# A change to a kernel

A Trainium2 kernel in raw Bass. Each change is traced through the code before it is run; then its result is given, and at the end why.

## The inputs

From the reference program:

~~~python
D_MODEL = 1024
BATCH = 1
SEQ = 128
DEPTH = 1
DEC_BATCH = 1
DEC_SEQ = 256
PAST_LEN = 128
GRID_W = 64
HEAD_DIM = 64
ATTN_HEADS = 8
KV_HEADS = 2
GQA_GROUP = ATTN_HEADS // KV_HEADS
ATTN_WIDTH = ATTN_HEADS * HEAD_DIM
KV_WIDTH = KV_HEADS * HEAD_DIM
ATTN_IN = ATTN_WIDTH + 2 * KV_WIDTH
ATTN_SCALE = HEAD_DIM ** -0.5
Q_BLOCK = 128
ROPE_THETA = 10000.0
ROPE_HALF = HEAD_DIM // 2
ROPE_FREQS = ROPE_HALF // 2
RWKV_HEAD = 64
RWKV_HEADS = 8
RWKV_WIDTH = RWKV_HEADS * RWKV_HEAD
DECAY_RANK = 64
ICLR_RANK = 64
GATE_RANK = 128
RWKV_SIZES = (RWKV_WIDTH, RWKV_WIDTH, RWKV_WIDTH, DECAY_RANK, DECAY_RANK, ICLR_RANK, ICLR_RANK, GATE_RANK)
RWKV_IN = 3 * RWKV_WIDTH + 2 * DECAY_RANK + 2 * ICLR_RANK + GATE_RANK
D_IN = ATTN_IN + RWKV_IN
MIX_WIDTH = ATTN_WIDTH + RWKV_WIDTH
DECAY_SCALE = 0.606531
GN_EPS = 64e-5
N_EXPERTS = 64
TOP_K = 6
N_GROUPS = 8
TOPK_GROUPS = 4
EXPERT_FF = 256
SHARED_FF = 256
ROUTED_SCALE = 2.5
EPS = 1e-6
f32 = jnp.float32
~~~

The reference program's inputs, by name, type and shape:

~~~text
x_prompt: float32 [1, 128, 1024]
x_sample: float32 [1, 256, 1024]
c: float32 [1, 1024]
cache_k: float32 [1, 1, 128, 2, 64]
cache_v: float32 [1, 1, 128, 2, 64]
state_rwkv: float32 [1, 1, 2, 8, 64, 64]
c_ctx: float32 [1024]
w_ada: float32 [1, 1024, 6144]
b_ada: float32 [1, 6144]
g_pre_mix: float32 [1, 1024]
g_post_mix: float32 [1, 1024]
g_pre_ffn: float32 [1, 1024]
g_post_ffn: float32 [1, 1024]
w_in: float32 [1, 1024, 2688]
w_out: float32 [1, 1024, 1024]
q_gain: float32 [1, 64]
k_gain: float32 [1, 64]
mu_prev: float32 [1, 1920]
mu_next: float32 [1, 1920]
decay_w0: float32 [1, 2, 512]
decay_w2: float32 [1, 2, 64, 512]
iclr_a0: float32 [1, 2, 512]
iclr_a2: float32 [1, 2, 64, 512]
gate_g2: float32 [1, 128, 512]
k_k: float32 [1, 512]
k_a: float32 [1, 512]
r_k: float32 [1, 8, 64]
lnx_g: float32 [1, 512]
lnx_b: float32 [1, 512]
router_w: float32 [1, 1024, 64]
router_b: float32 [1, 64]
expert_wg: float32 [1, 64, 1024, 256]
expert_wu: float32 [1, 64, 1024, 256]
expert_wd: float32 [1, 64, 256, 1024]
shared_wg: float32 [1, 1024, 256]
shared_wu: float32 [1, 1024, 256]
shared_wd: float32 [1, 256, 1024]
~~~

## The kernel

This version passes the check below. Parts that the changes do not touch are left out, as marked.

~~~python
from contextlib import ExitStack
import numpy as np
import concourse.bass as bass
from concourse import mybir
F32 = mybir.dt.float32
I32 = mybir.dt.int32
U32 = mybir.dt.uint32
ALU = mybir.AluOpType
ACT = mybir.ActivationFunctionType
AX = mybir.AxisListType
P = 128
D = 1024
KC = D // P
TT = 3
T = TT * P
# ... lines 16 to 23 left out
E_N = 64
TOP_K = 6
# ... lines 26 to 28 left out
N_STATIC, N_SINGLE = 4, 12
N_PAIR = (E_N - N_SINGLE) // 2
N_UNIT = N_SINGLE + N_PAIR
OVER = P * N_UNIT
N_LIST = OVER + T * E_N
NSLOT = 5
def unit_order():
# ... lines 36 to 45 left out
    out, at = [], 0
# ... lines 47 to 50 left out
UNITS = unit_order()
LOADS = [(n, r) for n, (_, ranks, _) in enumerate(UNITS) for r in ranks]
STEPS = [("S", 0), ("S", 1), ("S", 2)] + [("E", m) for m in range(N_UNIT)]
N_STEP = len(STEPS)
STEP_OF = {m: n for n, (kind, m) in enumerate(STEPS) if kind == "E"}
S_LAST = STEPS.index(("S", 2))
PARTS = (slice(0, 640), slice(640, D))
DV, PV = PARTS
# ... lines 59 to 64 left out
def offsets(parts):
    out, at = {}, 0
# ... lines 67 to 70 left out
OFF_C, N_C = offsets(CONSTS)
OFF_E, N_E = offsets(EARLY)
def constant_arrays():
# ... lines 74 to 116 left out
    hs = np.zeros((P, 9, 18))
# ... lines 118 to 136 left out
def turn_read(key):
    kind, i = key
# ... lines 139 to 151 left out
BLOCKS = ((0, 1, 2), (0, 2, 1))
BANK = {("L", 0): 2, ("LT", 0): 4, ("MT", 0): 0, ("RB", 0): 6, ("RK", 0): 2,
# ... lines 154 to 159 left out
def program(nc, A, O):
    ctx = ExitStack()
    with ctx:
# ... lines 163 to 165 left out
        def sem(name):
            if name not in names:
                names[name] = ctx.enter_context(nc.semaphore(name))
            return names[name]
        ps = ctx.enter_context(nc.psum_tensor("ps", [P, 8, 512], F32))
        const = sb("const", N_C)
# ... lines 172 to 174 left out
        adarow = sb("adarow", 2 * 1024)
# ... lines 176 to 183 left out
        def ar(at, n):
            return arena[:, at:at + n]
        def sm(at, n=1):
            return small[:, at:at + n]
        w2d, w2a, g2 = (early[:, N_E + 512 * i:N_E + 512 * i + 512] for i in range(3))
        res = early[:, 0:3 * D].rearrange("p (t n) -> p t n", t=TT)
# ... lines 190 to 199 left out
        LT = [ar(2048 + 1024 * d, 1024).rearrange("p (u t) -> p u t", u=8) for d in range(2)]
        Y = [ar(4096 + 1024 * d, 512).rearrange("p (j h t) -> p j h t", j=4, h=2) for d in range(2)]
        MT = [ar(6144 + 1024 * d, 1024).rearrange("p (u t) -> p u t", u=8) for d in range(2)]
        RB = [ar(8192 + 1024 * d, 1024).rearrange("p (u t) -> p u t", u=8) for d in range(2)]
        RK = [ar(10240 + 1024 * d, 1024).rearrange("p (u t) -> p u t", u=8) for d in range(2)]
# ... lines 205 to 216 left out
        NRING = 6
# ... lines 218 to 233 left out
        woA = [ar(at, D) for at in (20528, 16944, R4 + 7296, R4 + 8320)]
        woR = [ar(at, D) for at in (R4, R4 + D, R4 + 2 * D, R4 + 5760)]
# ... lines 236 to 240 left out
        gbon = adarow[:, 0:1536].rearrange("p (t n) -> p t n", t=TT)
# ... lines 242 to 255 left out
        zero = sm(684).to_broadcast([P, P])
        mod_d = nc.dram_tensor("mod_scratch", [2, 6 * D], F32).ap()
        h2_d = nc.dram_tensor("h2_scratch", [T, D], F32).ap()
        slot_at = [21552, 6144, 0, 12288, 27696]
        slot13 = [ar(s, 4096) for s in slot_at]
        slotd = [ar(s + 4096, 2048) for s in slot_at]
# ... lines 262 to 265 left out
        xg = [adarow[:, 0:D], adarow[:, D:2 * D], ar(37936, D), ar(40368, D)]
        xgT = [ar(18480 + D * i, D).rearrange("p (c t) -> p c t", c=KC) for i in range(2)]
        yb = [ar(20528, D), modrow[:, 0:D]]
        fscr = ar(12288, D)
        ysh = ar(R4, 3072).rearrange("p (t n) -> p t n", t=TT)
# ... lines 271 to 274 left out
        lists = ar(43040, 4 * N_UNIT).bitcast(I32).rearrange("p (u w) -> p u w", w=4)
        slist = ar(41816, 4 * N_STATIC).bitcast(I32).rearrange("p (u w) -> p u w", w=4)
        olist = ar(39600, 768).bitcast(I32).rearrange("p (b e w) -> p b e w", b=3, e=E_N)
        def te(at):
            return ar(at, 192).rearrange("p (t e) -> p t e", t=TT)
        oht = ar(39600, 384).rearrange("p (k e) -> p k e", k=TOP_K)
# ... lines 281 to 286 left out
        p1 = ar(41112, TT * N_STATIC).rearrange("p (t s) -> p t s", t=TT)
        tcnt = ar(41124, N_STATIC)
# ... lines 289 to 294 left out
        flagc = ar(41840, 1)
        flagi = ar(41841, 1)[0:1, :].bitcast(I32)
        ix = ar(41844, 4).bitcast(I32)
        sel = ar(41872, 1152).rearrange("p (t k e) -> p t k e", t=TT, k=TOP_K)
        onehot = [ar(41872 + P * i, P) for i in range(9)] + [ar(39600 + P * i, P) for i in range(3)]
        iota1, iota = sm(300, P), sm(428, E_N)
# ... lines 301 to 308 stand in the diff
            return early[0:parts, 3072 + at:3072 + at + n]
        ranks_c = rk(0, 66)
# ... lines 311 to 316 stand in the diff
        list_d = nc.dram_tensor("slot_lists", [N_LIST, 4], I32).ap()
        def cc(at, n=1):
            return col[:, at:at + n]
        def lanes(ap):
            return ap.unsqueeze(1).unsqueeze(1).to_broadcast([P, 2, 4, ap.shape[1]])
        def unit_list(m):
            return slist[:, m, :] if m < N_STATIC else lists[:, UNITS[m][0], :]
# ... lines 324 to 331 left out
        def _(sp):
            sp.dma_start(sm(16, 16), A["cvec"]).then_inc(sem("d_cvec"), 16)
            def ada(k):
                if k >= KC:
                    sp.wait_ge(sem("ada_in"), k - 2)
                elif k >= NRING:
                    sp.wait_ge(sem("ada_in"), k - NRING + 1)
                sp.dma_start(ring[k], A["w_ada"][k]).then_inc(sem(f"d_big{k % NRING}"), 16)
# ... lines 340 to 347 left out
            sp.dma_start(const[:, :], A["c_main"]).then_inc(sem("d_const"), 16)
# ... lines 349 to 361 left out
            for g in range(2):
                sp.dma_start(adarow[:, g * 1024:(g + 1) * 1024], A["adarows"][g]).then_inc(sem("d_rows"), 16)
# ... lines 364 to 370 left out
            sp.wait_ge(sem("zero"), 3)
# ... lines 372 to 376 left out
            for t in range(TT):
                sp.dma_start(res[:, t, :], A["x"][t * P:(t + 1) * P, :]).then_inc(sem("d_mb"), 16)
            for i, n in enumerate(("lnx_g", "lnx_b")):
                sp.dma_start(lnx[:, i, :], A[n].partition_broadcast(P)).then_inc(sem("d_early"), 16)
# ... lines 381 to 385 left out
            sp.dma_start(rbias, A["router_b"].partition_broadcast(P)).then_inc(sem("d_route"), 16)
# ... lines 387 to 400 left out
            for a, sec in enumerate((2, 4, 3)):
                for s in range(2):
                    sp.dma_start(MB[:, a, s, :], mod_d[s, sec * D:(sec + 1) * D].partition_broadcast(P)
                                 ).then_inc(sem("d_mb"), 16)
            sp.dma_start(slot13[4], A["shared13"]).then_inc(sem("d_shared"), 16)
            sp.dma_start(slotd[4], A["shared_wd"]).then_inc(sem("d_shared"), 16)
            def load_13(j, e):
                k = j % NSLOT
                if j >= NSLOT:
                    sp.wait_ge(sem("gu_ps"), STEP_OF[LOADS[j - NSLOT][0]] + 1)
                sp.dma_start(slot13[k], A["w13"][e]).then_inc(sem(f"d_w13{k}"), 16)
            def load_d(j, e):
                k = j % NSLOT
                if j >= NSLOT:
                    sp.wait_ge(sem("dn_ps"), STEP_OF[LOADS[j - NSLOT][0]] + 1)
                sp.dma_start(slotd[k], A["wd"][e]).then_inc(sem(f"d_wd{k}"), 16)
            def load_expert(j, e):
                load_13(j, e)
                load_d(j, e)
# ... lines 420 to 423 left out
                sp.dma_start(h2_d[t * P:(t + 1) * P, :], h2[:, t, :]).then_inc(sem("d_h2"), 16)
            load_expert(2, 2)
            sp.wait_ge(sem("gu_ps"), S_LAST + 1)
            sp.wait_ge(sem("d_h2"), 48)
            load_expert(3, 3)
            sp.wait_ge(sem("rank"), 6)
# ... lines 430 to 446 stand in the diff
                sp.wait_ge(sem("dn_ps"), N_STEP)
                for b in range(3):
                    with sp.Fori(0, E_N) as e:
                        sp.dma_start(slot13[0], A["w13"][e]).then_inc(sem("d_ov"), 16)
# ... lines 451 to 457 stand in the diff
                for hf in range(2):
                    n = slice(hf * TOP_K * D // 2, (hf + 1) * TOP_K * D // 2)
                    sp.dma_start(yk[t][:, n], src[:, n]).then_inc(sem(f"d_big{2 * t + hf}"), 16)
            for t in range(TT):
                for i, n in enumerate(PARTS):
                    sp.wait_ge(sem("fin"), 2 * t + i + 1)
                    sp.dma_start(O["y"][t * P:(t + 1) * P, n], res[:, t, n]).then_inc(sem("d_out"), 16)
            sp.wait_ge(sem("d_out"), 16 * 12)
        @block.gpsimd
        def _(pool):
            pool.memset(sm(684), 0.0).then_inc(sem("zero"), 1)
            pool.memset(csil.rearrange("p c m -> p (c m)"), 0.0).then_inc(sem("csil"), 1)
            def store_mod(g):
                pool.wait_ge(sem("mod_ev"), g)
                for i in range(4):
                    n = 4 * g + i
                    pool.dma_start(mod_d[:, n * 512:(n + 1) * 512],
# ... lines 475 to 515 left out
            for d in range(2):
                pool.memset(SD[d], 0.0).then_inc(sem("zero"), 1)
            pool.wait_ge(sem("mod_st"), 128)
            pool.dma_start(list_d, A["c_list"]).then_inc(sem("d_list"), 16)
# ... lines 520 to 534 left out
            for b in range(3):
                pool.memset(xg[b], 0.0).then_inc(sem("zero"), 1)
            pool.wait_ge(sem("zero"), 6)
            pool.wait_ge(sem("d_h2"), 48)
            pool.wait_ge(sem("slist"), 2)
            last_token, last_row = T - 1, T * TOP_K - 1
            def gather(n):
                if n >= 4:
                    pool.wait_ge(sem("xt2"), n - 3)
                pool.indirect_dma_start(out=xg[n % 4], out_offset=None, in_=h2_d,
                                        in_offset=bass.IndirectOffsetOnAxis(ap=unit_list(n)[:, 1:2], axis=0),
                                        bounds_check=last_token, oob_is_err=False).then_inc(sem(f"d_xg{n % 4}"), 16)
            def scatter(n):
                pool.wait_ge(sem("yv"), STEP_OF[n] + 1)
                pool.wait_ge(sem("ya"), STEP_OF[n] + 1)
                pool.indirect_dma_start(out=yk_d,
                                        out_offset=bass.IndirectOffsetOnAxis(ap=unit_list(n)[:, 0:1], axis=0),
                                        in_=yb[n % 2], in_offset=None, bounds_check=last_row,
                                        oob_is_err=False).then_inc(sem(f"d_sc{n % 2}"), 16)
            gather(0)
            gather(1)
            gather(2)
            pool.wait_ge(sem("d_list"), 16)
            for t in range(TT):
                pool.wait_ge(sem("route"), 4 + t)
                for k in range(t * TOP_K, (t + 1) * TOP_K):
                    pool.indirect_dma_start(out=list_d,
                                            out_offset=bass.IndirectOffsetOnAxis(ap=desti[:, k:k + 1], axis=0),
                                            in_=rec[:, k, :], in_offset=None, bounds_check=N_LIST - 1,
                                            oob_is_err=False).then_inc(sem("d_list"), 16)
# ... lines 565 to 586 stand in the diff
                        pool.tensor_copy(ix, olist[:, b, bass.ds(e, 1), :].rearrange("p e w -> p (e w)")
                                         ).then_inc(sem("over"), 1)
                        pool.wait_ge(sem("d_h2"), 48)
                        pool.wait_ge(sem("over"), n * 11 + 1)
                        pool.sem_inc(sem("go"), 1)
                        pool.indirect_dma_start(out=xg[0], out_offset=None, in_=h2_d,
                                                in_offset=bass.IndirectOffsetOnAxis(ap=ix[:, 1:2], axis=0),
                                                bounds_check=last_token, oob_is_err=False).then_inc(sem("d_ovx"), 16)
                        pool.wait_ge(sem("d_list"), 16 * (TT * TOP_K + 2))
                        pool.wait_ge(sem("over"), n * 11 + 10)
                        pool.sem_inc(sem("go"), 1)
                        pool.indirect_dma_start(out=yk_d, out_offset=bass.IndirectOffsetOnAxis(ap=ix[:, 0:1], axis=0),
                                                in_=yb[0], in_offset=None, bounds_check=last_row,
                                                oob_is_err=False).then_inc(sem("d_ovx"), 16)
                        pool.wait_ge(sem("d_ovx"), (n + 1) * 32)
                        pool.sem_inc(sem("over"), 1)
            pool.sem_inc(sem("scat"), 1)
        @block.scalar
        def _(act):
            n_own = [0]
            def own(ins):
                n_own[0] += 1
                ins.then_inc(sem("act_own"), 1)
                act.wait_ge(sem("act_own"), n_own[0])
# ... lines 611 to 621 left out
            act.activation(rstd, ss, ACT.Sqrt, scale=1.0 / D, bias=cst("eps")).then_inc(sem("ss"), 1)
            act.wait_ge(sem("moda"), 3)
            for t in range(TT):
                act.wait_ge(sem("xt_ps"), 2 * t + 2)
                for c in range(4, 8):
                    ins = act.activation(hT[:, c, t * P:(t + 1) * P], ps[:, 3 + 2 * t, (c - 4) * P:(c - 3) * P],
                                         ACT.Identity, scale=Acol[:, min(t, 1), c:c + 1],
                                         bias=mcol[:, 0, min(t, 1), c:c + 1])
                ins.then_inc(sem("ht_act"), 1)
            def z(i):
                act.wait_ge(sem("z_ps"), i + 1)
                b = ps[:, TURN_BANK["z", i], 0:T]
                if i < I_W - 1:
                    ins = act.activation(raw[:, i, :], b, ACT.Copy)
                elif i < I_W:
                    ins = act.activation(vown.rearrange("p a t -> p (a t)"), b, ACT.Copy)
# ... lines 638 to 645 left out
                else:
                    j = Z_ORDER[z_place(i)[2]]
                    ins = act.activation(zs[:, j, :], b, ACT.Copy, scale=c1[:, j:j + 1])
                ins.then_inc(sem("z_act"), 1)
            def norm_root(bank, n):
                act.wait_ge(sem("nrm"), n)
                act.activation(rs18, ps[0:18, bank, 0:T], ACT.Sqrt, scale=cst("nscale")[0:18, :],
                               bias=cst("nbias")[0:18, :]).then_inc(sem("nrm"), 1)
            def exponents(n):
# ... lines 655 to 658 left out
                for e, i in enumerate(heads):
                    at = i // 2 * P if n < 2 else 0
                    o = e * nk * P
                    act.activation(Pb[:, o:o + nk * P], ps[:, 1 + i % 2, at:at + nk * P], ACT.Exp,
                                   bias=nmx[:, e:e + 1], accum_out=rsum[:, e:e + 1]).then_inc(sem("ex"), 1)
            def probs_t(n):
# ... lines 665 to 667 left out
                act.activation(PTb[:, 0:512], ps[:, 3, :], ACT.Copy).then_inc(sem("pt_ev"), 1)
                if n >= 2:
                    act.activation(PTb[:, 512:768], ps[:, 4, 0:256], ACT.Copy).then_inc(sem("pt_ev"), 1)
            def decays(dj):
                act.wait_ge(sem("cs"), dj + 1)
                act.activation(Ebuf[:, dj], Ibuf[:, dj], ACT.Exp, scale=-DECAY_SCALE)
                act.activation(Ibuf[:, dj], Ibuf[:, dj], ACT.Exp, scale=DECAY_SCALE).then_inc(sem("ei"), 1)
# ... lines 675 to 691 left out
            act.activation(kown, ps[:, 2, 0:P], ACT.Copy).then_inc(sem("kown"), 1)
            act.activation(kall[:, P:2 * P], ps[:, 2, P:2 * P], ACT.Copy).then_inc(sem("kown"), 1)
# ... lines 694 to 697 left out
            for kv in range(2):
                act.wait_ge(sem("dup_ps"), kv + 1)
                act.activation(kdup[:, kv, :], ps[:, 3 + kv, :], ACT.Copy).then_inc(sem("kown"), 1)
# ... lines 701 to 725 left out
            for j in range(4):
                act.activation(sqB[:, j, :], zs[:, 4 + j, :], ACT.Square, scale=cc(C_KK + j)).then_inc(sem("sq"), 1)
# ... lines 728 to 761 left out
            for p in range(3):
                for d in range(2):
                    for par in range(2):
                        act.wait_ge(sem("lt_ps"), 4 * p + 2 * d + par + 1)
                        act.activation(LT[d][:, 4 * par:4 * par + 4, :].rearrange("p u t -> p (u t)"),
                                       ps[:, BANK["LT", d] + par, :], ACT.Copy).then_inc(sem("lt_ev"), 1)
                    for par in range(2):
                        act.wait_ge(sem("rk_ps"), 4 * p + 2 * d + par + 1)
                        act.activation(RK[d][:, 4 * par:4 * par + 4, :].rearrange("p u t -> p (u t)"),
                                       ps[:, BANK["RK", d] + par, :], ACT.Copy).then_inc(sem("rk_ev"), 1)
                for l in range(len(LEVELS) + 1):
# ... lines 773 to 781 left out
                    if p < 2 and l < 4:
# ... lines 783 to 786 left out
                        act.activation(bktok[d][:, 4 * h:4 * h + 4, :].rearrange("p a t -> p (a t)"),
                                       ps[:, 2 + l % 2, :], ACT.Copy).then_inc(sem("bk_ev"), 1)
# ... lines 789 to 794 left out
                for k in range(2):
                    for d in range(2):
                        h = d if k == 0 else 1 - d
                        act.wait_ge(sem("w_ps"), 4 * p + 2 * k + d + 1)
                        act.activation(Ws[d][:, :, h, :], ps[:, 6 + d, :].rearrange("p (j h v) -> p j h v", j=4, h=2)[:, :, h, :],
                                       ACT.Copy, scale=-1.0).then_inc(sem("w_ev"), 1)
# ... lines 801 to 807 left out
            for t in range(TT):
                act.wait_ge(sem("rw_ps"), t + 1)
                act.activation(rwT[:, :, t * P:(t + 1) * P], ps[:, 6 + t % 2, :].rearrange("p (a t) -> p a t", a=4),
                               ACT.Copy).then_inc(sem("rw_ev"), 1)
            def y_first(t):
# ... lines 813 to 819 left out
                act.activation(ry[:, t:t + 1], ssy[:, t:t + 1], ACT.Sqrt, scale=1.0 / D, bias=cst("eps")
                               ).then_inc(sem("yrt"), 1)
            def y_second(t):
                act.wait_ge(sem("x1"), t + 1)
                if t:
                    act.wait_ge(sem("xsq"), t)
                act.activation(h2[:, t, :], res[:, t, :], ACT.Square, accum_out=ssx[:, t:t + 1]).then_inc(sem("xsq"), 1)
                act.wait_ge(sem("xsq"), t + 1)
                act.activation(rx[:, t:t + 1], ssx[:, t:t + 1], ACT.Sqrt, scale=1.0 / D, bias=cst("eps")
                               ).then_inc(sem("xrt"), 1)
            def h2_t(t):
                for hf in range(2):
                    act.wait_ge(sem("ht2_ps"), 2 * t + hf + 1)
                    act.activation(h2T[:, 4 * hf:4 * hf + 4, t * P:(t + 1) * P],
                                   ps[:, 6 + hf, :].rearrange("p (c t) -> p c t", c=4), ACT.Copy
# ... lines 835 to 852 left out
            def tokens_t(m):
                act.wait_ge(sem("xt2"), m + 1)
                if m >= 2:
                    act.wait_ge(sem("gu_ps"), STEP_OF[m - 2] + 1)
                act.activation(xgT[m % 2][:, 4:8, :].rearrange("p c t -> p (c t)"), ps[:, 1, :], ACT.Copy
                               ).then_inc(sem("xta"), 1)
            def out_half(n):
                kind, m = STEPS[n]
                act.wait_ge(sem("dn_ps"), n + 1)
                if kind == "S":
                    act.activation(ysh[:, m, 512:1024], ps[:, 6, :], ACT.Copy).then_inc(sem("ya"), 1)
                    return
                if m >= 2:
                    act.wait_ge(sem(f"d_sc{m % 2}"), 16 * (m // 2))
                act.activation(yb[m % 2][:, 512:1024], ps[:, 6, :], ACT.Copy,
                               scale=unit_list(m)[:, 2:3].bitcast(F32)).then_inc(sem("ya"), 1)
            def hidden_t(n):
                act.wait_ge(sem("at2"), n + 1)
                if n >= 2:
                    act.wait_ge(sem("dn_ps"), n - 1)
                act.activation(hidT[n % 2].rearrange("p c t -> p (c t)"), ps[:, 4, 0:2 * P], ACT.Copy
# ... lines 874 to 878 left out
            out_half(0)
            for n in range(2, N_STEP):
                kind, m = STEPS[n]
                if n == N_STEP - 1:
                    out_half(n - 1)
                silu(n)
                if n + 1 < N_STEP:
                    tokens_t(STEPS[n + 1][1])
                if n < N_STEP - 1:
# ... lines 888 to 893 stand in the diff
                for b in range(3):
                    with act.Fori(0, E_N) as e:
                        n = e + b * E_N
                        act.wait_ge(sem("over"), n * 11 + 2)
                        act.activation(xgT[0].rearrange("p c t -> p (c t)"),
                                       ps[:, 0:2, :].rearrange("p a n -> p (a n)"), ACT.Copy).then_inc(sem("over"), 1)
                        act.wait_ge(sem("over"), n * 11 + 4)
                        act.activation(sgl[0], ps[:, 2, 0:FF], ACT.Silu).then_inc(sem("over"), 1)
                        act.wait_ge(sem("over"), n * 11 + 7)
                        act.activation(hidT[0].rearrange("p c t -> p (c t)"), ps[:, 4, 0:2 * P], ACT.Copy
                                       ).then_inc(sem("over"), 1)
                        act.wait_ge(sem("over"), n * 11 + 9)
# ... lines 906 to 912 stand in the diff
                act.wait_ge(sem("xsq"), TT + 2 * t + 1)
                own(act.activation(bst[:, t:t + 1], sst[:, t:t + 1], ACT.Identity, scale=1.0 / D, bias=cst("eps")))
                act.wait_ge(sem("moe"), t + 1)
                act.activation(fscr[:, DV], ysh[:, t, DV], ACT.Square, accum_out=ssx[:, t:t + 1]
                               ).then_inc(sem("xsq"), 1)
                act.wait_ge(sem("xsq"), TT + 2 * t + 2)
                act.activation(rx[:, t:t + 1], ssx[:, t:t + 1], ACT.Sqrt, scale=1.0 / D, bias=bst[:, t:t + 1]
                               ).then_inc(sem("xrt"), 1)
        @block.vector
        def _(dve):
            n_own = [0]
            def own(ins):
                n_own[0] += 1
                ins.then_inc(sem("dve_own"), 1)
                dve.wait_ge(sem("dve_own"), n_own[0])
            told = {}
            def tell(ins, name):
                told[name] = told.get(name, 0) + 1
                ins.then_inc(sem(name), 1)
                dve.wait_ge(sem(name), told[name])
            def mod(g):
# ... lines 934 to 936 left out
                b = adarow[:, (g - 1) * 1024:(g - 1) * 1024 + 512]
                m = adarow[:, (g - 1) * 1024 + 512:g * 1024]
# ... lines 939 to 943 left out
                tell(dve.tensor_tensor(out, out, m, ALU.mult), "mod_ev")
            dve.wait_ge(sem("ss"), 4)
            own(dve.reciprocal(rstd, rstd))
            for t in range(TT):
                tell(dve.tensor_scalar(xin[:, t, :], xin[:, t, :], rstd[:, t:t + 1], None, ALU.mult), "xn")
# ... lines 949 to 953 left out
            tell(dve.tensor_tensor(mod_a, ps[:, 0, :], ada_a, ALU.add), "moda")
# ... lines 955 to 970 left out
            def shift(i):
# ... lines 972 to 975 left out
                for m, off in ((C_MP, -1), (C_MN, 1)):
                    for lo, hi in ((0, P), (P, T)):
# ... lines 978 to 981 left out
                        if (m, lo) == (C_MN, P):
                            tell(ins, "z_dve")
# ... lines 984 to 1070 left out
            dve.wait_ge(sem("zero"), 1)
# ... lines 1072 to 1254 left out
            dve.wait_ge(sem("d_mb"), 144)
# ... lines 1256 to 1277 left out
            def tokens_t(m):
                dve.wait_ge(sem("xt2"), m + 1)
                if m >= 2:
                    dve.wait_ge(sem("gu_ps"), STEP_OF[m - 2] + 1)
                dve.tensor_copy(xgT[m % 2][:, 0:4, :].rearrange("p c t -> p (c t)"), ps[:, 0, :]
                                ).then_inc(sem("xtv"), 1)
            def out_half(n):
                kind, m = STEPS[n]
                dve.wait_ge(sem("dn_ps"), n + 1)
                if kind == "S":
                    dve.tensor_copy(ysh[:, m, 0:512], ps[:, 5, :]).then_inc(sem("yv"), 1)
                    return
                if m >= 2:
                    dve.wait_ge(sem(f"d_sc{m % 2}"), 16 * (m // 2))
                dve.tensor_scalar(yb[m % 2][:, 0:512], ps[:, 5, :], unit_list(m)[:, 2:3].bitcast(F32), None,
                                  ALU.mult).then_inc(sem("yv"), 1)
# ... lines 1294 to 1319 left out
            own(dve.memset(em[:, :, TOP_K:8], -1e30))
# ... lines 1321 to 1335 left out
            dve.tensor_copy(vals[:, :, :, 2], gate[:, :, 0:N_STATIC])
            own(dve.tensor_tensor(vals[:, :, :, 0], q[:, :, 0:N_STATIC], wide(tok6, N_STATIC), ALU.add))
# ... lines 1338 to 1340 left out
            own(dve.scalar_tensor_tensor(out=p1, in0=pos[:, :, 0:N_STATIC], scalar=1.0, in1=emask[:, :, 0:N_STATIC],
                                         op0=ALU.add, op1=ALU.mult))
            for s in range(N_STATIC):
                for t in range(TT):
                    ins = dve.tensor_scalar(onehot[TT * s + t], iota1, p1[:, t, s:s + 1], None, ALU.is_equal)
# ... lines 1346 to 1348 left out
            made = ps[:, 1, 0:4 * N_STATIC].rearrange("p (s w) -> p s w", w=4)
            own(dve.tensor_scalar(tcnt, made[:, :, 3], -float(BIG), float(BIG), ALU.mult, ALU.add))
# ... lines 1351 to 1360 left out
            own(dve.tensor_scalar(base, ps[:, 0, 320:384], N_SINGLE + N_PAIR - 0.5, float(64 * N_UNIT - N_PAIR),
# ... lines 1362 to 1364 left out
            dve.tensor_scalar(place, iota[0:E_N, :], rcol, None, ALU.is_equal).then_inc(sem("rank"), 1)
            own(dve.tensor_scalar(cap, cap, 128.0, None, ALU.add))
            own(dve.tensor_tensor(pdif, pos, rep(cap, TT), ALU.subtract))
            own(dve.scalar_tensor_tensor(out=pmain, in0=pos, scalar=float(N_UNIT), in1=rep(base, TT),
                                         op0=ALU.mult, op1=ALU.add))
            own(dve.scalar_tensor_tensor(out=pover, in0=pdif, scalar=float(E_N), in1=rep(iota, TT),
                                         op0=ALU.mult, op1=ALU.add))
            own(dve.tensor_scalar(pdif, pdif, -0.5, None, ALU.is_gt))
            own(dve.scalar_tensor_tensor(out=pover, in0=pover, scalar=float(OVER), in1=pmain,
# ... lines 1374 to 1376 left out
            def by_choice(t, v):
                own(dve.tensor_tensor(oht, sel[:, t], rep(v[:, t, :], TOP_K), ALU.mult))
            gk = rec[:, :, 2].bitcast(F32).rearrange("p (t k) -> p t k", t=TT)
            def choices(t):
                own(dve.tensor_tensor(sel[:, t], rep(q[:, t, :], TOP_K), wide(kplace[:, t, :], E_N), ALU.is_equal))
# ... lines 1382 to 1385 left out
                dve.tensor_copy(desti[:, t * TOP_K:(t + 1) * TOP_K], dest[:, t, :]).then_inc(sem("route"), 1)
# ... lines 1387 to 1389 left out
            out_half(0)
# ... lines 1391 to 1393 left out
            for n in range(2, N_STEP):
                kind, m = STEPS[n]
                if n == N_STEP - 1:
                    out_half(n - 1)
                hidden(n)
                if n + 1 < N_STEP:
# ... lines 1400 to 1410 stand in the diff
                for b in range(3):
                    with dve.Fori(0, E_N) as e:
                        n = e + b * E_N
                        dve.wait_ge(sem("over"), n * 11 + 5)
                        dve.tensor_tensor(hid[0], sgl[0], ps[:, 2, FF:2 * FF], ALU.mult).then_inc(sem("over"), 1)
# ... lines 1416 to 1438 stand in the diff
            ident = cst("ident")
            def mm(out, lhsT, rhs, start=True, stop=True):
                return pe.matmul(out, lhsT, rhs, start=start, stop=stop, skip_group_check=True)
            def tr(out, in_, n=P):
                return pe.transpose(out, in_, ident[0:n, 0:n])
            def ada(k):
# ... lines 1445 to 1447 left out
                pe.wait_ge(sem(f"d_big{k % NRING}"), 16 * (k // NRING + 1))
# ... lines 1449 to 1462 left out
            def z(i):
                b = turn(("z", i))
                if I_LORA <= i < I_K:
# ... lines 1466 to 1469 left out
                    r = slice(64 * d, 64 * d + 64)
# ... lines 1471 to 1493 left out
            halves = (slice(0, 64), slice(64, P))
# ... lines 1495 to 1518 left out
            def scores(n):
# ... lines 1520 to 1523 left out
                for i in heads:
                    h, at = 4 * kv + i, i // 2 * P if n < 2 else 0
# ... lines 1526 to 1528 left out
            def probs_t(n):
# ... lines 1530 to 1533 left out
                for kt in range(nk):
                    for e in range(len(heads)):
                        at = kt * 256 + e * P
# ... lines 1537 to 1663 left out
            values_t(2)
            z(36)
            pe.wait_ge(sem("pm"), 9)
            pe.wait_ge(sem("prep"), 4)
            pe.wait_ge(sem("vt_ev"), 2 * TT)
            def products(p, d, kind):
# ... lines 1670 to 1687 stand in the diff
                if p:
                    pe.wait_ge(sem("o_ev"), 2 * p)
                else:
                    pe.wait_ge(sem("pm"), 10)
                    pe.wait_ge(sem("prep"), 5)
                products(p, 0, "MT")
# ... lines 1694 to 1699 left out
                products(p, 1, "L")
# ... lines 1701 to 1709 left out
                for l in range(len(LEVELS) + 1):
                    for d in range(2):
# ... lines 1712 to 1716 left out
                        if l == len(LEVELS):
                            continue
# ... lines 1719 to 1724 left out
                        for j in range(4):
                            for h, par in ((0, 0), (1, 1), (0, 1), (1, 0)):
                                xs = X[d][halves[h], 2 * j + par, :].rearrange("p (n a s) -> p n a s", a=2, s=s)[:, :, d, :]
                                ins = mm(ps[halves[par], BANK["HZ", d] + h, 32 * j:32 * j + 32],
                                         LT[d][halves[h], 4 * par + j, halves[h]], xs)
                        ins.then_inc(sem("h_ps"), 1)
                    if l == len(LEVELS):
                        continue
# ... lines 1733 to 1738 left out
                    for d in range(2):
                        pe.wait_ge(sem("h_ev"), 10 * p + 2 * l + d + 1)
                        pe.wait_ge(sem("t_ev"), 12 * p + 2 * l + d + 1)
                        for j in range(4):
                            for par, h in ((0, 0), (1, 1), (0, 1), (1, 0)):
                                ins = mm(ps[halves[h], BANK["HZ", d] + par, 32 * j:32 * j + 32],
                                         Y[d][halves[par], j, h, :], Hs[d][halves[par], h, j, :])
                        ins.then_inc(sem("zz_ps"), 1)
                    if p < 2 and l < 4:
# ... lines 1748 to 1754 left out
                        m, at = (bM, kM)[h], BLOCKS[d][p] * P
                        for j in range(4):
                            ins = tr(ps[:, 2 + l % 2, j * P:(j + 1) * P], m[:, 4 * d + j, at:at + P])
# ... lines 1758 to 1774 left out
                    pe.wait_ge(sem("sp"), 2)
                if p == 2:
                    pe.wait_ge(sem("s_ev"), 4)
                for d in range(2):
                    blk = BLOCKS[d][p]
                    first = [True, True]
                    for j in range(4):
                        for h in range(2):
                            ts = slice(blk * P + 64 * h, blk * P + 64 * h + 64)
# ... lines 1784 to 1815 left out
                for d in range(2):
                    blk = BLOCKS[d][p]
                    ts = slice(blk * P, (blk + 1) * P)
# ... lines 1819 to 1947 left out
            def up_step(n):
                kind, m = STEPS[n]
# ... lines 1950 to 1954 left out
                _, ranks, at = UNITS[m]
                pe.wait_ge(sem("xtv"), m + 1)
                pe.wait_ge(sem("xta"), m + 1)
                for j in at:
                    pe.wait_ge(sem(f"d_w13{j % NSLOT}"), 16 * (j // NSLOT + 1))
                if len(ranks) == 1:
                    up(2 + n % 2, xgT[m % 2], s13(at[0] % NSLOT), "gu_ps")
                    return
                for c in range(KC):
                    for i in range(2):
                        r = slice(64 * i, 64 * i + 64)
                        ins = mm(ps[r, 2 + n % 2, :], xgT[m % 2][:, c, r], s13(at[i] % NSLOT)[:, c, :],
# ... lines 1967 to 1973 left out
            def down_step(n):
                kind, m = STEPS[n]
                pe.wait_ge(sem("hta"), n + 1)
                if n:
                    pe.wait_ge(sem("yv"), n)
                    pe.wait_ge(sem("ya"), n)
                if kind == "S":
                    down(5, hidT[n % 2], sd(4), "dn_ps")
                    return
                _, ranks, at = UNITS[m]
                for j in at:
                    pe.wait_ge(sem(f"d_wd{j % NSLOT}"), 16 * (j // NSLOT + 1))
                if len(ranks) == 1:
                    down(5, hidT[n % 2], sd(at[0] % NSLOT), "dn_ps")
                    return
                for hf in range(2):
                    for c in range(2):
                        for i in range(2):
                            r = slice(64 * i, 64 * i + 64)
                            ins = mm(ps[r, 5 + hf, :], hidT[n % 2][:, c, r],
                                     sd(at[i] % NSLOT)[:, c, hf * 512:(hf + 1) * 512], c == 0, c == 1)
                ins.then_inc(sem("dn_ps"), 1)
# ... lines 1996 to 2004 left out
            for n in range(2, N_STEP):
                kind, m = STEPS[n]
                if n == N_STEP - 1:
                    down_step(n - 1)
                up_step(n)
                if n + 1 < N_STEP:
                    tokens_t(STEPS[n + 1][1])
                if n < N_STEP - 1:
# ... lines 2013 to 2017 left out
            down_step(N_STEP - 1)
            pe.wait_ge(sem("route"), 9)
            flag = pe.value_load(flagi[0:1, 0:1], min_val=0, max_val=1)
            with pe.If(flag > 0):
                pe.wait_ge(sem("yv"), N_STEP)
                pe.wait_ge(sem("ya"), N_STEP)
                for b in range(3):
                    with pe.Fori(0, E_N) as e:
# ... lines 2026 to 2028 left out
                            ins = tr(ps[:, c // 4, (c % 4) * P:(c % 4 + 1) * P], xg[0][:, c:D:KC])
                        ins.then_inc(sem("over"), 1)
                        pe.wait_ge(sem("over"), n * 11 + 3)
                        pe.wait_ge(sem("d_ov"), (n + 1) * 32)
                        up(2, xgT[0], s13(0), "over")
                        pe.wait_ge(sem("over"), n * 11 + 6)
# ... lines 2035 to 2047 stand in the diff
    def tiles(v, n):
        return v.reshape(n, P).T
    a = {"c_main": main, "c_early": early}
    a["x"] = np.concatenate([f["x_prompt"][0], f["x_sample"][0]], 0)
    a["cvec"] = np.stack([f["c_ctx"], f["c"][0]], 0).reshape(2, P, KC).transpose(1, 2, 0).reshape(P, 2 * KC)
# ... lines 2053 to 2058 left out
    zero = np.zeros(D, np.float32)
    gains = np.stack([zero, zero, f["g_post_mix"][0], zero, f["g_pre_ffn"][0], f["g_post_ffn"][0]])
    one = np.ones(D, np.float32)
    gains = np.stack([zero, zero, f["g_post_mix"][0], one, f["g_pre_ffn"][0], f["g_post_ffn"][0]])
# ... lines 2063 to 2086 left out
    rec = np.zeros((P, TT, TOP_K, 4), np.int32)
    token = np.arange(T, dtype=np.int32).reshape(TT, P).T
    rec[..., 0] = token[:, :, None] * TOP_K + np.arange(TOP_K, dtype=np.int32)
# ... lines 2090 to 2092 left out
    choice = np.arange(TOP_K, dtype=np.float32)
    a["c_route"] = np.concatenate([
        np.tile(row + 1, (P, 1)), np.tile(row[:E_N], (P, 1)), rec.reshape(P, -1).view(np.float32),
        np.tile((TOP_K * tile[:, None] + choice + 1).reshape(1, -1), (P, 1)),
        (TOP_K * (P * tile[None, :] + row[:, None]) - TOP_K * tile - 1)], 1).astype(np.float32)
    vals = np.zeros((P, TT, N_STATIC, 4), np.float32)
# ... lines 2099 to 2103 left out
    key = np.where(e < N_STATIC, 1e6 - 1e5 * e, 63 - e).astype(np.float32)
# ... lines 2105 to 2110 left out
def kernel(**inputs):
# ... lines 2112 to 2114 left out
    arrays, ins, outs = {}, {}, {}
    for name, a in host_layout(inputs).items():
        arrays[f"in_{name}"] = a
        ins[name] = nc.dram_tensor(f"in_{name}", a.shape, mybir.dt.from_np(a.dtype), kind="ExternalInput").ap()
    for name, shape in OUTS:
        outs[name] = nc.dram_tensor(f"out_{name}", shape, F32, kind="ExternalOutput").ap()
# ... lines 2121 to 2126 left out
~~~

## The check

Each version is built for the chip and then run in the instruction-level simulator with its race detector on. The run must end, and the outputs must be finite and agree with the reference within bounds. A version can fail by a data race, a semaphore race, a deadlock, NaN or inf, wrong values, a read of memory that it has not written, or a refusal by the build. The simulator fills memory that was never written with NaN and refuses most reads of bytes that still belong to an earlier tile.

## Change 1, to the kernel above

~~~diff
--- before.py
+++ after.py
@@ -301,8 +301,10 @@
         rec = sm(492, 72).bitcast(I32).rearrange("p (k w) -> p k w", w=4)
         kplace, tok6 = sm(564, 18).rearrange("p (t k) -> p t k", t=TT), sm(582, TT)
         rbias = sm(585, E_N)
-        Gf = ar(27696, 2 * D).rearrange("p (s n) -> p s n", s=2)
-        yk = [ar(s, TOP_K * D) for s in (21552, 0, 6144)]
+        Gf = [ar(41872, D), const[:, P:P + D]]
+        yk = [ar(slot_at[i], TOP_K * D) for i in (4, 0, 1)]
+        ygf = [adarow[:, 0:D], adarow[:, D:2 * D], ar(37936, D)]
+        zrow, tokf, tok3 = ar(41872, D), ar(41396, 1), ar(41400, TT)
         ssx, rx = sm(269, 3), sm(272, 3)
         sst, bst = sm(275, 3), sm(278, 3)
         def rk(at, n, parts=P):
@@ -311,6 +313,7 @@
         keyr, keyc, ahead = rk(66, E_N, E_N), rk(130, 1, E_N), rk(132, E_N, E_N)
         base, cap, rcol, place = rk(196, E_N), rk(260, E_N), rk(324, 1, E_N), rk(326, E_N, E_N)
         expert_at = rk(390, E_N, 1).bitcast(I32)
+        last_at = rk(456, TT * P)
         pmain, pdif = (a.rearrange("p (t e) -> p t e", t=TT) for a in (rk(456, 192), rk(648, 192)))
         vals = rk(840, 48).rearrange("p (t s w) -> p t s w", t=TT, s=N_STATIC)
         yk_d = nc.dram_tensor("expert_rows", [T * TOP_K, D], F32).ap()
@@ -430,17 +433,19 @@
             def expert(j):
                 r = LOADS[j][1]
                 return sp.value_load(expert_at[0:1, r:r + 1], min_val=0, max_val=E_N - 1)
-            for j in range(N_STATIC, E_N):
+            for j in range(N_STATIC, E_N - 1):
                 load_13(j, expert(j))
                 if j == N_STATIC + 2:
                     sp.wait_ge(sem("dn_ps"), S_LAST + 1)
                 if j - 2 >= N_STATIC:
                     load_d(j - 2, expert(j - 2))
+            load_d(E_N - 3, expert(E_N - 3))
+            load_13(E_N - 1, expert(E_N - 1))
             for j in range(E_N - 2, E_N):
                 load_d(j, expert(j))
-            sp.wait_ge(sem("dn_ps"), STEP_OF[LOADS[E_N - NSLOT][0]] + 1)
+            sp.wait_ge(sem("d_list"), 16 * (TT * TOP_K + 3))
             for s in range(2):
-                sp.dma_start(Gf[:, s, :], mod_d[s, 5 * D:6 * D].partition_broadcast(P)).then_inc(sem("d_mb"), 16)
+                sp.dma_start(Gf[s], mod_d[s, 5 * D:6 * D].partition_broadcast(P)).then_inc(sem("d_mb"), 16)
             sp.wait_ge(sem("route"), 9)
             flag = sp.value_load(flagi[0:1, 0:1], min_val=0, max_val=1)
             with sp.If(flag > 0):
@@ -451,7 +456,7 @@
                         sp.dma_start(slotd[0], A["wd"][e]).then_inc(sem("d_ov"), 16)
                         sp.wait_ge(sem("over"), (e + b * E_N + 1) * 11)
                         sp.sem_inc(sem("go"), 1)
-            sp.wait_ge(sem("dn_ps"), N_STEP)
+            sp.wait_ge(sem("dn_ps"), N_STEP - 1)
             sp.wait_ge(sem("scat"), 1)
             for t in range(TT):
                 src = yk_d[t * P * TOP_K:(t + 1) * P * TOP_K, :].rearrange("(p k) n -> p (k n)", k=TOP_K)
@@ -565,22 +570,30 @@
             pool.memset(xg[3], 0.0).then_inc(sem("zero"), 1)
             pool.wait_ge(sem("zero"), 7)
             gather(3)
+            pool.memset(zrow, 0.0).then_inc(sem("zero"), 1)
             scatter(0)
             pool.wait_ge(sem("d_list"), 16 * (TT * TOP_K + 1))
             pool.dma_start(lists, list_d[0:OVER].rearrange("(p u) w -> p u w", p=P)).then_inc(sem("d_list"), 16)
             pool.wait_ge(sem("d_list"), 16 * (TT * TOP_K + 2))
-            for n in range(1, N_UNIT):
+            gather(4)
+            pool.wait_ge(sem("zero"), 8)
+            pool.indirect_dma_start(out=yk_d,
+                                    out_offset=bass.IndirectOffsetOnAxis(ap=unit_list(N_UNIT - 1)[:, 0:1], axis=0),
+                                    in_=zrow, in_offset=None, bounds_check=last_row,
+                                    oob_is_err=False).then_inc(sem("d_list"), 16)
+            scatter(1)
+            for n in range(2, N_UNIT - 1):
                 if n + 3 < N_UNIT:
                     gather(n + 3)
                 scatter(n)
             pool.wait_ge(sem("route"), 9)
             flag = pool.value_load(flagi[0:1, 0:1], min_val=0, max_val=1)
             for i in range(2):
-                pool.wait_ge(sem(f"d_sc{i}"), 16 * (N_UNIT // 2))
+                pool.wait_ge(sem(f"d_sc{i}"), 16 * ((N_UNIT - i) // 2))
             with pool.If(flag > 0):
                 pool.dma_start(olist, list_d[OVER:N_LIST].rearrange("(b p e) w -> p b e w", b=3, p=P)
                                ).then_inc(sem("d_list"), 16)
-                pool.wait_ge(sem("d_list"), 16 * (TT * TOP_K + 3))
+                pool.wait_ge(sem("d_list"), 16 * (TT * TOP_K + 4))
                 for b in range(3):
                     with pool.Fori(0, E_N) as e:
                         n = e + b * E_N
@@ -888,6 +901,8 @@
                     out_half(n - 1)
                 hidden_t(n)
             out_half(N_STEP - 1)
+            act.activation(yb[1][:, 0:512], ps[:, 5, :], ACT.Copy,
+                           scale=unit_list(N_UNIT - 1)[:, 2:3].bitcast(F32)).then_inc(sem("yv"), 1)
             act.wait_ge(sem("route"), 9)
             flag = act.value_load(flagi[0:1, 0:1], min_val=0, max_val=1)
             with act.If(flag > 0):
@@ -906,7 +921,7 @@
                         act.activation(yb[0], ps[:, 5:7, :].rearrange("p a n -> p (a n)"), ACT.Copy,
                                        scale=ix[:, 2:3].bitcast(F32)).then_inc(sem("over"), 1)
             for t in range(TT):
-                act.wait_ge(sem("rows_ps"), t + 1)
+                act.wait_ge(sem("rows_ps"), TT + t + 1)
                 act.wait_ge(sem("xsq"), TT + 2 * t)
                 act.activation(fscr[:, PV], ps[:, t, 0:D - 640], ACT.Square, accum_out=sst[:, t:t + 1]
                                ).then_inc(sem("xsq"), 1)
@@ -1400,11 +1415,16 @@
                     tokens_t(STEPS[n + 1][1])
                 if n < N_STEP - 1:
                     out_half(n - 1)
+                if n == STEP_OF[6]:
+                    own(dve.tensor_copy(tokf, unit_list(N_UNIT - 1)[:, 1:2]))
+                    for t in range(TT):
+                        own(dve.tensor_scalar(tok3[:, t:t + 1], tokf, float(1 - P * t), None, ALU.add))
+                        own(dve.tensor_scalar(last_at[:, t * P:(t + 1) * P], iota1, tok3[:, t:t + 1], None,
+                                              ALU.is_equal))
                 if n == S_LAST + 1:
                     dve.wait_ge(sem("route"), 8)
                     own(dve.tensor_reduce(flagc[0:1, :], ps[0:1, 7, 192:320], AX.X, ALU.max))
                     dve.tensor_scalar(flagi, flagc[0:1, :], float(OVER), None, ALU.is_ge).then_inc(sem("route"), 1)
-            out_half(N_STEP - 1)
             dve.wait_ge(sem("route"), 9)
             flag = dve.value_load(flagi[0:1, 0:1], min_val=0, max_val=1)
             with dve.If(flag > 0):
@@ -1416,23 +1436,31 @@
             def total(t, ks):
                 for k in ks:
                     dve.wait_ge(sem(f"d_big{2 * t + 2 * k // TOP_K}"), 16 * (3 * KC // NRING + 1))
-                    ins = dve.tensor_tensor(ysh[:, t, DV], ysh[:, t, DV], yk[t][:, k * D:k * D + 640], ALU.add)
-                    own(ins) if k < TOP_K - 1 else tell(ins, "moe")
+                    own(dve.tensor_tensor(ysh[:, t, DV], ysh[:, t, DV], yk[t][:, k * D:k * D + 640], ALU.add))
+            def add_last(t):
+                dve.wait_ge(sem("rows_ps"), TT)
+                own(dve.tensor_tensor(ysh[:, t, 0:512], ysh[:, t, 0:512], ps[:, 3 + t, :], ALU.add))
+                tell(dve.tensor_tensor(ysh[:, t, 512:640], ysh[:, t, 512:640], ps[:, 6, t * P:(t + 1) * P], ALU.add),
+                     "moe")
+                own(dve.tensor_tensor(ygf[t][:, DV], ysh[:, t, DV], Gf[min(t, 1)][:, DV], ALU.mult))
             def final(t):
-                s = min(t, 1)
+                dve.wait_ge(sem("xsq"), TT + 2 * t + 1)
+                own(dve.tensor_tensor(ygf[t][:, PV], ps[:, t, 0:D - 640], Gf[min(t, 1)][:, PV], ALU.mult))
                 dve.wait_ge(sem("xrt"), TT + t + 1)
                 own(dve.reciprocal(rx[:, t:t + 1], rx[:, t:t + 1]))
-                for n, y in ((DV, ysh[:, t, DV]), (PV, ps[:, t, 0:D - 640])):
-                    own(dve.scalar_tensor_tensor(out=ysh[:, t, n], in0=y, scalar=rx[:, t:t + 1],
-                                                 in1=Gf[:, s, n], op0=ALU.mult, op1=ALU.mult))
-                    tell(dve.tensor_tensor(res[:, t, n], res[:, t, n], ysh[:, t, n], ALU.add), "fin")
+                for n in PARTS:
+                    tell(dve.scalar_tensor_tensor(out=res[:, t, n], in0=ygf[t][:, n], scalar=rx[:, t:t + 1],
+                                                  in1=res[:, t, n], op0=ALU.mult, op1=ALU.add), "fin")
             total(0, range(TOP_K))
-            total(1, range(3))
+            total(1, range(TOP_K))
             dve.wait_ge(sem("d_mb"), 144 + 32)
+            add_last(0)
+            total(2, range(3))
             final(0)
-            total(1, range(3, TOP_K))
-            total(2, range(TOP_K))
+            add_last(1)
+            total(2, range(3, TOP_K))
             final(1)
+            add_last(2)
             final(2)
         @block.tensor
         def _(pe):
@@ -1670,18 +1698,22 @@
                 lh, rh, name = {"L": (aM, bM, "l_ps"), "LT": (bM, aM, "lt_ps"), "MT": (kM, aM, "m_ps"),
                                 "RB": (bM, rM, "m_ps"), "RK": (kM, rM, "rk_ps")}[kind]
                 at = BLOCKS[d][p] * P
-                for par in range(2):
-                    r, b = halves[par], BANK[kind, d] + par
-                    for j in range(4):
-                        if kind == "L":
-                            for h in range(2):
-                                ts = slice(at + 64 * h, at + 64 * h + 64)
-                                ins = mm(ps[halves[h], b, j * 64:(j + 1) * 64], lh[r, 4 * d + j, ts], rh[r, 4 * d + j, ts])
-                        else:
-                            ts = slice(at, at + P)
-                            ins = mm(ps[:, b, j * P:(j + 1) * P], lh[r, 4 * d + j, ts], rh[r, 4 * d + j, ts])
-                    if kind != "L" or par:
-                        ins.then_inc(sem(name), 1)
+                ts = slice(at, at + P)
+                for j in range(4):
+                    if kind == "L":
+                        for h, par in ((0, 0), (1, 1), (0, 1), (1, 0)):
+                            r, hs = halves[par], slice(at + 64 * h, at + 64 * h + 64)
+                            ins = mm(ps[halves[h], BANK[kind, d] + par, j * 64:(j + 1) * 64],
+                                     lh[r, 4 * d + j, hs], rh[r, 4 * d + j, hs])
+                        continue
+                    for par in range(2):
+                        r = halves[par]
+                        ins = mm(ps[:, BANK[kind, d] + par, j * P:(j + 1) * P], lh[r, 4 * d + j, ts],
+                                 rh[r, 4 * d + j, ts])
+                        if j == 3:
+                            ins.then_inc(sem(name), 1)
+                if kind == "L":
+                    ins.then_inc(sem(name), 1)
             for p in range(3):
                 products(p, 0, "L")
                 products(p, 0, "LT")
@@ -2035,13 +2067,25 @@
                         hid_t(4, hid[0], "over")
                         pe.wait_ge(sem("over"), n * 11 + 8)
                         down(5, hidT[0], sd(0), "over")
-            pe.wait_ge(sem("ya"), N_STEP)
-            for t in range(TT):
+            def rows(t):
                 mm(ps[:, t, 0:D - 640], ident, ysh[:, t, PV], True, False)
                 for k in range(TOP_K):
                     pe.wait_ge(sem(f"d_big{2 * t + 2 * k // TOP_K}"), 16 * (3 * KC // NRING + 1))
-                    ins = mm(ps[:, t, 0:D - 640], ident, yk[t][:, k * D + 640:(k + 1) * D], False, k == TOP_K - 1)
-                ins.then_inc(sem("rows_ps"), 1)
+                    ins = mm(ps[:, t, 0:D - 640], ident, yk[t][:, k * D + 640:(k + 1) * D], False, False)
+                return ins
+            def last_unit(t):
+                at = last_at[:, t * P:(t + 1) * P]
+                mm(ps[:, 3 + t, :], at, yb[1][:, 0:512])
+                mm(ps[:, 6, t * P:(t + 1) * P], at, yb[1][:, 512:640])
+                return mm(ps[:, t, 0:D - 640], at, yb[1][:, PV], t > 0, True)
+            rows(0)
+            pe.wait_ge(sem("yv"), N_STEP)
+            pe.wait_ge(sem("ya"), N_STEP)
+            for t in range(TT):
+                last_unit(t).then_inc(sem("rows_ps"), 1)
+            pe.sem_inc(sem("rows_ps"), 1)
+            for t in range(1, TT):
+                rows(t).then_inc(sem("rows_ps"), 1)
 def host_layout(inputs):
     f = {k: np.ascontiguousarray(np.asarray(v)) for k, v in inputs.items()}
     main, early = constant_arrays()
~~~

### Trace

1. The hunks, in order.
 - Buffers: `Gf` moves to `ar(41872, D)` and `const[:, P:P + D]`. `yk` follows slots 4, 0, 1. New names are `ygf`, `zrow`, `tokf`, `tok3` and `last_at`.
 - SP: the load order at the tail changes, there is a `d_list` wait before `Gf`, and the `yk` loads wait for `dn_ps` N_STEP - 1.
 - Pool: `zrow` memset, zero scatter on `d_list`, no scatter of the last unit, and new `d_sc` and `d_list` totals.
 - Act: takes both halves of the last unit (`yv`), and waits on `rows_ps` from TT + 1.
 - DVE: builds `last_at`, drops its last `out_half`, and adds `add_last` and a new `final`.
 - PE: `products` is reordered; the tail becomes `rows` and `last_unit` with banks 0 to 6 and `rows_ps`.

2. `yk` against weights still in use. N_PAIR = 26 and N_UNIT = 38, so N_STEP = 41. There are 64 loads over 5 slots, and loads 59, 60, 61, 62, 63 sit in slots 4, 0, 1, 2, 3. If the last unit is a pair it uses loads 62 and 63, that is slots 2 and 3, at 0 and 12288. `yk` takes 27696, 21552 and 6144, each 6144 wide, so the two sets are disjoint. `dn_ps` >= 40 covers steps 0 to 39, the users of slots 4, 0, 1. The body of `unit_order` is left out; its printed results do not contradict this.

3. The SP tail. The loop now ends at j = 62: `load_13(62)`, then `load_d(60)`. Then come `load_d(61)`, `load_13(63)`, `load_d(62)` and `load_d(63)`. Every load appears once, so no consumer lacks a completion.

4. `d_list` total: 1 initial, 18 record scatters, 1 for `lists`, 1 zero scatter, so 21 = TT * TOP_K + 3. SP's wait is 336, so `Gf[0]` overwrites `zrow` only after the zero scatter has landed. The overflow path then adds one more, and +4 matches. Pool waits at +2 before the zero scatter, when only 20 can have been issued.

5. Is 41872 free when `zrow` is cleared? `sel` and `onehot` share it. Pool has waited `route` >= 6 before the last record scatters, and the DVE increments `route` for t = 2 after copying `desti`, whose making uses `sel`. The memset follows. `zero` goes 7 to 8 and is awaited before the scatter. `const[:, P:P + D]` rests on the order of CONSTS, whose lines are left out; no verdict is drawn from it.

6. Scatter counts. Units 0 to 36 are scattered: 19 even, 18 odd. `(38 - 0) // 2` = 19 and `(38 - 1) // 2` = 18. Act's `out_half` for m = 37 waits `d_sc1` >= 16 * 18, which units 1 to 35 supply. No deadlock here.

7. `yv` now comes from two engines. The DVE gives 40, the last for step 39; PE's `down_step(40)` waits `yv` >= 40 and Act's copy follows `dn_ps` 41. The 41st increment is therefore ordered after the others.

8. `last_at` covers 456 to 840 of the rank area, over `pmain` and `pdif`, both finished with when the DVE reaches n = 9. Is `lists` loaded by then? `out_half(8)` handles unit 5 and waits `d_sc1` >= 32, hence scatters 1 and 3, which Pool issues after awaiting `lists`. `tokf` at 41396 and `tok3` at 41400 lie past `xg[3]`, which ends at 41392. With `float(1 - P * t)` against `iota1` = row + 1, the one-hot maps a slot to its token. The zero scatter clears the `expert_rows` entries that this product replaces.

9. `products`: kind L puts j innermost-equal columns in disjoint quadrants or banks, and its single increment follows the last matmul. Other kinds increment at j = 3 for each par, two per call, as before. For each par the last write still carries its own increment.

10. PSUM banks in the tail. `rows(0)` uses bank 0, whose readers were covered by `xtv` and `xta`. `last_unit` uses banks 3, 4, 5 and 6 after `yv` and `ya` reach 41; banks 2 and 4 were read before `hta`. Three starts in bank 6 are complete single products in disjoint columns, and clearing bits leaves data intact.

11. `rows_ps`: three from `last_unit`, one from `pe.sem_inc(sem("rows_ps"), 1)`, then 5 and 6. Act for t = 0 waits 4, which needs all four. The DVE in `add_last` waits 3. Could the bare increment stand in for the third `last_unit`? The Trainium skill, on PSUM, says a sequencer-only increment may fire while earlier matmuls are in flight. No wait stands between that matmul and this increment. Then 3 can be reached with `last_unit(2)` unfinished, and bank 6 could be read while written. That is possible on a schedule where the sequencer runs ahead, and depends on how the simulator orders `sem_inc`.

12. Accumulation in banks 0, 1 and 2. For t = 0, `rows(0)` starts with `True`, adds six rows, and `last_unit(0)` runs with `t > 0` = False, so it adds. The total is shared plus routed plus last unit.
 For t = 1, `last_unit(1)` runs first, with start True: bank 1, columns 0 to 383, holds the last unit's columns 640 to 1023. Then `rows(1)` begins with `mm(ps[:, t, 0:D - 640], ident, ysh[:, t, PV], True, False)`. By the Trainium skill's PSUM page, a start clears the bits and overwrites what the matmul writes. Both outputs are the same 384 columns on 128 partitions, so the last unit's part vanishes. The six following matmuls add `yk` rows, but the entries of the last unit were zeroed in DRAM. t = 2 is the same in bank 2.

13. Does anything restore it? `add_last` covers only columns 0 to 639. `final` reads `ps[:, t, 0:D - 640]` after `rows(t)`. Act's sum of squares reads the same bank, so the norm also lacks it. Tokens 128 to 383 routed to the last unit lose one expert's share in columns 640 to 1023. The average load is 2304 / 64 = 36 tokens an expert, so two low-ranked experts very probably have tokens there. The values stay finite.

14. Weighing. The overwrite by `rows(1)` and `rows(2)` occurs on every schedule. The substitution of `sem_inc` for the third matmul is only possible, though it would be reported earlier if the detector models it. The forecast is finite but wrong outputs, with a semaphore race as the alternative.

Verdict before the run: it gives wrong values (chance of passing: 5 in 100).

### Result

The version failed with a semaphore race.

~~~text
SemaphoreRace: DVE (I-5594) waits for semaphore $225 rows_ps >= 3, which can be met by PE (I-10540) (incremented it to 1), PE (I-10543) (incremented it to 2), PE (I-10546) (incremented it to 3) and also by PE (I-10540) (incremented it to 1), PE (I-10543) (incremented it to 2), PE (I-10546) (incremented it to 3), PE (I-10547) (incremented it to 4), PE (I-10560) (incremented it to 5): on hardware the wait may pass after either.
~~~

## Trying a fix

Step 11: I-10547, which lifts `rows_ps` to 4, is the bare `pe.sem_inc`, unordered after I-10546. Remove it and lower Act's waits by one. Steps 12 and 13's overwrite is mended too. In the overflow branch, `olist` also raises `d_list`, beyond SP's wait of 336; Pool is given a wait for those 336 first.

~~~diff
--- before.py
+++ after.py
@@ -592,4 +592,5 @@
                 pool.wait_ge(sem(f"d_sc{i}"), 16 * ((N_UNIT - i) // 2))
             with pool.If(flag > 0):
+                pool.wait_ge(sem("d_list"), 16 * (TT * TOP_K + 3))
                 pool.dma_start(olist, list_d[OVER:N_LIST].rearrange("(b p e) w -> p b e w", b=3, p=P)
                                ).then_inc(sem("d_list"), 16)
@@ -922,5 +923,5 @@
                                        scale=ix[:, 2:3].bitcast(F32)).then_inc(sem("over"), 1)
             for t in range(TT):
-                act.wait_ge(sem("rows_ps"), TT + t + 1)
+                act.wait_ge(sem("rows_ps"), TT + t)
                 act.wait_ge(sem("xsq"), TT + 2 * t)
                 act.activation(fscr[:, PV], ps[:, t, 0:D - 640], ACT.Square, accum_out=sst[:, t:t + 1]
@@ -2069,8 +2070,9 @@
                         down(5, hidT[0], sd(0), "over")
             def rows(t):
-                mm(ps[:, t, 0:D - 640], ident, ysh[:, t, PV], True, False)
+                mm(ps[:, t, 0:D - 640], ident, ysh[:, t, PV], t == 0, False)
                 for k in range(TOP_K):
                     pe.wait_ge(sem(f"d_big{2 * t + 2 * k // TOP_K}"), 16 * (3 * KC // NRING + 1))
-                    ins = mm(ps[:, t, 0:D - 640], ident, yk[t][:, k * D + 640:(k + 1) * D], False, False)
+                    ins = mm(ps[:, t, 0:D - 640], ident, yk[t][:, k * D + 640:(k + 1) * D], False,
+                             t > 0 and k == TOP_K - 1)
                 return ins
             def last_unit(t):
@@ -2078,5 +2080,5 @@
                 mm(ps[:, 3 + t, :], at, yb[1][:, 0:512])
                 mm(ps[:, 6, t * P:(t + 1) * P], at, yb[1][:, 512:640])
-                return mm(ps[:, t, 0:D - 640], at, yb[1][:, PV], t > 0, True)
+                return mm(ps[:, t, 0:D - 640], at, yb[1][:, PV], t > 0, t == 0)
             rows(0)
             pe.wait_ge(sem("yv"), N_STEP)
@@ -2084,5 +2086,4 @@
             for t in range(TT):
                 last_unit(t).then_inc(sem("rows_ps"), 1)
-            pe.sem_inc(sem("rows_ps"), 1)
             for t in range(1, TT):
                 rows(t).then_inc(sem("rows_ps"), 1)
~~~

Only matmuls now raise `rows_ps`, in program order: three from `last_unit`, then two from `rows`. Act's waits become 3, 4 and 5, matching that total, and the DVE's 3 needs all of `last_unit`. Banks 1 and 2 start once, in `last_unit`, and `rows` adds to them. The added Pool wait is met by the zero scatter. The remaining risk is `Gf[1]` over `const`, whose layout is left out, and other aliases at the tail. Chance of passing: 76 in 100.

The patched version passed the check.

The pass confirms that removing the bare increment and counting Act's waits down cures the `rows_ps` race, though not on a chip, where the patched version was not run. It keeps the change and its overlap. The flags that let `rows` add in banks 1 and 2 follow from the code, but no run tested them alone. Nor did one test the Pool wait, which orders `olist` after the zero scatter, in the overflow branch only.

## Why change 1 failed

An increment that a wait did not count is safe when it is ordered after the wait, or after the increments that the wait counted; the bare one was ordered after neither. The Trainium skill's PSUM page decides this: a sequencer instruction waits only for earlier ones to be dispatched. Before the change each `rows_ps` increment rode on a matmul, and matmuls complete in program order.

A chip would be exposed too (not run): `add_last(0)` reads bank 6 while `last_unit(2)` may write it on the same partitions, a PSUM collision, and the value read may be wrong.

The trace in hindsight. Step 11 found the cause: "Then 3 can be reached with `last_unit(2)` unfinished". The error is in step 14, which called the substitution "only possible" and ranked the overwrite first because it occurs "on every schedule". It granted that the race would be reported earlier "if the detector models it", but gave that too little weight: the check is stated to run with a race detector, and a semaphore race need not be met by a run to count. The final comparison comes after the whole run; the wait comes before it.

The second fault, in steps 12 and 13, is real by the code and the PSUM page, but no run showed it: the first one stopped at the race, and the patched version mends both. There `t == 0` makes `rows(1)` and `rows(2)` accumulate, while `last_unit(1)` and `last_unit(2)` still start with `t > 0`.

Step 4 counted the 21 `d_list` completions rightly, but did not ask whether the overflow branch's `olist` load could stand in for the zero scatter in SP's wait. By the code Pool awaits the full counts of `d_sc0` and `d_sc1`, whose later scatters follow the zero scatter on the same queue, before that load, so its sentence that `Gf[0]` overwrites `zrow` only after the zero scatter has landed holds in that branch too.

To carry over. When a change adds an increment that some wait on the same semaphore does not count, check that it is ordered after that wait or after the increments that the wait counts. A bare `sem_inc` is not ordered after the completion of the engine instructions before it, unless a wait or a drain between them covers that completion. Rank such an unordered increment ahead of a wrong value that only the final comparison would show.
